# A change to a kernel

A Trainium2 kernel in Tile. Each change is traced through the code before it is run; then its result is given, and at the end why.

## The inputs

From the reference program:

~~~python
D_MODEL = 1024
BATCH = 1
SEQ = 256
DEPTH = 2
N_HEADS = 16
HEAD_DIM = D_MODEL // N_HEADS
D_FF = 4 * D_MODEL
N_MIXERS = 2
N_A_LAYERS = (DEPTH + 1) // 2
N_B_LAYERS = DEPTH // 2
NUM_BUCKETS = 32
MAX_DISTANCE = 128
MOBA_BLOCK = 256
MOBA_TOPK = 3
MOBA_Q_CHUNK = 64
DSA_Q_LORA = 256
DSA_KV_LORA = 256
IDX_HEADS = 8
IDX_DIM = 64
DSA_TOPK_MAX = 256
DSA_Q_CHUNK = 128
DSA_IN_DIM = DSA_Q_LORA + DSA_KV_LORA + IDX_DIM + IDX_HEADS
EPS = 1e-6
NEG = -1e30
CHUNK = 64
Q_BLOCK = 128
NORM_EPS = 1e-6
NEG_INF = -1e30
N_EVEN = (DEPTH + 1) // 2
N_ODD = DEPTH // 2
RWKV_HEAD_DIM = 64
RWKV_WIDTH = D_MODEL // 2
RWKV_HEADS = RWKV_WIDTH // RWKV_HEAD_DIM
DECAY_LORA = 64
ICLR_LORA = 64
GATE_LORA = 160
RWKV_GN_EPS = 1e-5 * RWKV_HEAD_DIM
RWKV_SPLITS = (RWKV_WIDTH, 2 * RWKV_WIDTH, 3 * RWKV_WIDTH,
               3 * RWKV_WIDTH + DECAY_LORA, 3 * RWKV_WIDTH + DECAY_LORA + ICLR_LORA)
RWKV_COLS = 3 * RWKV_WIDTH + DECAY_LORA + ICLR_LORA + GATE_LORA
S5_GROUP = 16
def setup_inputs(seed=0):
    out = dict(first_inputs(seed))
    for name, value in second_inputs(seed + 1).items():
        if name != "x":
            out[name + "_2"] = value
    return out
def setup_inputs(seed=0):
    import zlib
    import numpy as np
    out = dict(_drawn_inputs(seed))
    spreads = {}
    factors = {'norm_xattn_2': 8.0,
     'norm_mem_2': 7.368,
     'xa_q_gain_2': 8.0,
     'xa_k_gain_2': 8.0,
     'rw_k_k_2': 2.722,
     'rw_ln_w_2': 5.502,
     'rw_ln_b_2': 3.686,
     's5_lam_re_2': 200.0,
     's5_b_glu_2': 8.0,
     'da_q_gain_2': 4.968,
     'da_k_gain_2': 5.774,
     'da_lam_q1_2': 8.0,
     'da_lam_q2_2': 2.897,
     'da_lam_k2_2': 3.914,
     'da_sub_gain_2': 3.243,
     'moe_b_router_2': 86.545}
    for name, (base, spread) in spreads.items():
        noise = np.random.default_rng([zlib.crc32(name.encode()), seed]).standard_normal(out[name].shape)
        drawn = base * np.exp(spread * noise) if base else spread * noise
        out[name] = jnp.asarray(drawn.astype(out[name].dtype))
    for name, factor in factors.items():
        out[name] = (out[name] * factor).astype(out[name].dtype)
    return out
~~~

## The kernel

This version passes the check below. Parts that the changes do not touch are left out, as marked.

~~~python
import math
from contextlib import ExitStack
import numpy as np
import concourse.bass as bass
import concourse.tile as tile
from concourse import mybir
F32 = mybir.dt.float32
F32R = mybir.dt.float32r
BF16 = mybir.dt.bfloat16
I32 = mybir.dt.int32
U8 = mybir.dt.uint8
AF = mybir.ActivationFunctionType
OP = mybir.AluOpType
AX = mybir.AxisListType
PSUM = bass.MemoryType.PSUM
# ... lines 16 to 22 stand in the diff
    k, n = w.shape
    return np.ascontiguousarray(w.reshape(k // (128 * kt), kt, 128, n).transpose(0, 2, 1, 3)).reshape(k // (128 * kt), 128, kt * n)
def colv(v):
    return np.ascontiguousarray(np.asarray(v).reshape(-1, 128).T)
# ... lines 27 to 34 left out
def constants():
# ... lines 36 to 46 left out
    mt = np.zeros((7, 128, 128), np.float32)
    for n in range(7):
        b = 1 << n
        mt[n] = (i // (2 * b) == j // (2 * b)) & (i // b % 2 == 1) & (j // b % 2 == 0)
# ... lines 51 to 56 left out
    e8 = np.arange(8)
# ... lines 58 to 72 left out
def host(inp):
# ... lines 74 to 76 left out
    cols = []
# ... lines 78 to 95 left out
    at, parts, where = 0, [], {}
    for n, v in cols:
        p = colv(v)
        where[n] = (at, p.shape[1])
        at += p.shape[1]
        parts.append(p)
    a["cols"] = np.ascontiguousarray(np.concatenate(parts, 1))
    a["rel_bias"] = g["rel_bias"]
    wq = g["moba_w_qkv"][0]
    a["moba_qk"] = t_a(wq[:, :2048])
    a["moba_v"] = t_d(wq[:, 2048:])
# ... lines 107 to 116 stand in the diff
    a["mem"] = g["mem_2"].reshape(2, 128, 1024)
    for i in range(2):
# ... lines 119 to 125 stand in the diff
        w = g[f"moe_w_{n}_2"][0]
        a["moe_" + n] = np.ascontiguousarray(w.reshape(8, 2, 4, 128, 7, 512).transpose(0, 4, 1, 3, 2, 5)).reshape(112, 128, 2048)
    w = g["moe_w_down_2"][0]
# ... lines 129 to 135 stand in the diff
    a["s5_c"] = np.stack([dup(g[f"s5_c_{n}_2"][0].transpose(2, 0, 1)) for n in ("re", "im")], 1)
# ... lines 137 to 143 stand in the diff
    a["ff_g"], a["ff_u"] = t_a(g["ff_w_gate_2"][0]), t_a(g["ff_w_up_2"][0])
    a["ff_d"] = t_d(g["ff_w_down_2"][0])
    w = g["da_w_qkv_2"][0]
    for i, n in enumerate("qkv"):
        a["da_" + n] = t_d(w[:, i * 1024:(i + 1) * 1024])
    a["da_o"] = t_d(g["da_w_o_2"][0])
    a["da_lam"] = np.stack([g[f"da_lam_{n}_2"][0] for n in ("q1", "q2", "k1", "k2")]).reshape(1, 256)
    for i in range(2):
        a[f"mlp_up{i}"] = t_a(g["mlp_w_up"][i])
        a[f"mlp_dn{i}"] = t_d(g["mlp_w_down"][i])
    return a, where
class Net:
    def __init__(self, tc, a, where, es):
        self.tc, self.nc, self.a, self.where = tc, tc.nc, a, where
        p = lambda name, bufs, **k: es.enter_context(tc.tile_pool(name=name, bufs=bufs, **k))
        self.con = p("con", 1)
        self.wp = p("wp", 3)
        self.xp = p("xp", 2)
        self.xt_es = es.enter_context(ExitStack())
        self.sm = p("sm", 3)
        self.ps = p("ps", 4, space=PSUM)
        self.dr = p("dr", 1, space=DRAM)
        self.xtp = self.xt_es.enter_context(tc.tile_pool(name="xt", bufs=2))
        nc = self.nc
        self.ident = self.con.tile([128, 128], F32, name="ident")
        nc.sync.dma_start(self.ident, a["c_ident"])
        nc_cols = a["cols"].shape[1]
        self.cols = self.con.tile([128, nc_cols], F32, name="cols")
        nc.scalar.dma_start(self.cols, a["cols"])
        self.mhalf = self.con.tile([128, 16], F32, name="mhalf")
        nc.vector.memset(self.mhalf, -0.5)
    def col(self, name, i=0, n=1):
        o, _ = self.where[name]
        return self.cols[:, o + i:o + i + n]
    def phase(self, name):
        self.ph = self.tc.tile_pool(name=name, bufs=2)
        return self.ph
    def w(self, src, n=2048):
# ... lines 182 to 192 stand in the diff
        return self.ps.tile([128, 512], F32, name="pt")
    def mm3(self, out, l, r, first, last):
        mm = self.nc.tensor.matmul
        mm(out, l[0], r[0], start=first, stop=False)
        mm(out, l[0], r[1], start=False, stop=False)
        mm(out, l[1], r[0], start=False, stop=last)
    def rstd(self, ss, n, eps, width=2):
        nc = self.nc
        v = self.sm.tile([128, width], F32, name="rstd_v")
# ... lines 202 to 205 left out
    def split(self, ps, hi, lo, scale=None):
        nc = self.nc
        if scale is None:
            nc.scalar.copy(hi, ps)
            nc.vector.tensor_tensor(lo, ps, hi.bitcast(F32), op=OP.subtract)
        else:
            nc.scalar.activation(hi, ps, AF.Copy, scale=scale)
            nc.vector.scalar_tensor_tensor(lo, ps, scale, hi.bitcast(F32), op0=OP.mult, op1=OP.subtract)
    def rms(self, xs, eps=1e-6):
# ... lines 215 to 223 left out
    def norm_t(self, xs, gname, perm=False):
        xn = self.rms(xs)
        hi = self.xtp.tile([128, 8, 256], F32R, name="xhi")
        lo = self.xtp.tile([128, 8, 256], F32R, name="xlo")
        for k2 in range(4):
            p = self.pt()
            for j in range(2):
                k = 2 * k2 + j
                for t in range(2):
# ... lines 233 to 235 left out
                    self.nc.tensor.transpose(o, xn[t][:, k * 128:(k + 1) * 128], self.ident)
            for j in range(2):
                k = 2 * k2 + j
                self.split(p[:, j * 256:j * 256 + 256], hi[:, k], lo[:, k], self.col(gname, k))
        return hi, lo
# ... lines 241 to 251 stand in the diff
    def step_d(self, acc, xt, src, kbase, first, last, kt=2):
        w = self.w(src)
        for k in range(kt):
            for t in range(2):
# ... lines 256 to 262 stand in the diff
        for u in range(n):
            self.step_d(acc, xt, src[u], 2 * u, u == 0, u == n - 1)
        return acc
# ... lines 266 to 292 left out
    def heads16(self, qt, kt, v, mask=None):
# ... lines 294 to 296 left out
        for hp in range(8):
            po = self.pt()
            for hh in range(2):
# ... lines 300 to 304 left out
                L = self.ph.tile([128, 384], F32, name="L")
# ... lines 306 to 309 left out
                P, _ = self.softmax(L, [(0, 128), (128, 256)])
# ... lines 311 to 320 left out
    def softmax(self, L, groups, scaled=True):
# ... lines 322 to 325 left out
        P = self.ph.tile([128, L.shape[1]], F32, name="P")
# ... lines 327 to 336 left out
    def moba(self, xs):
        nc, a = self.nc, self.a
        xt = self.norm_t(xs, "ln_attn0")
        acc = self.proj_d(xt, a["moba_v"])
# ... lines 341 to 348 left out
        at = lambda z: (lambda h: z[(h % 2) * 64:(h % 2) * 64 + 64, h // 2])
        o = self.heads16(at(q), at(k), v)
        return self.residual(xs, self.proj_d(o, a["moba_o"]))
    def dsa(self, xs):
        nc, a, ph = self.nc, self.a, self.ph
        xt = self.norm_t(xs, "ln_attn1")
        acc = [self.acc() for _ in range(2)]
        for u in range(2):
# ... lines 357 to 363 stand in the diff
        for t in range(2):
            o = pi[:, t * 72:t * 72 + 72]
            for k in range(8):
                for j, q in enumerate(xt):
# ... lines 368 to 382 left out
        for j, g in enumerate(("dsa_g_q", "dsa_g_kv")):
            hi = ph.tile([128, 2, 256], F32R, name=f"chi{j}", bufs=1)
            lo = ph.tile([128, 2, 256], F32R, name=f"clo{j}", bufs=1)
# ... lines 386 to 395 left out
        k2 = ph.tile([128, 2, 128], F32, name="k2", bufs=1)
# ... lines 397 to 437 left out
        self.small_a(self.w(a["dsa_uk"]), ckv, 1024, lambda m, p, n: nc.vector.tensor_copy(k[:, m:m + n], p))
        acc = self.open_d()
        self.step_d(acc, ckv, a["dsa_uv"], 0, True, True)
        v = self.token_major(acc)
        at = lambda z: (lambda h: z[(h % 2) * 64:(h % 2) * 64 + 64, h // 2])
        o = self.heads16(at(q), at(k), v, mask)
        return self.residual(xs, self.proj_d(o, a["dsa_o"]))
    def small_a(self, w, xt, n, put):
        for m in range(0, n // 128, 2):
# ... lines 447 to 454 stand in the diff
        for t in range(2):
            y = self.ph.tile([128, 1024], F32, name=f"{name}{t}", bufs=1)
            for c in range(2):
                self.nc.vector.tensor_copy(y[:, c * 512:c * 512 + 512], acc[t][c])
            v.append(y)
        return v
    def mlp(self, xs, i):
# ... lines 462 to 478 stand in the diff
        for t in range(2):
            y = self.xp.tile([128, 1024], F32, name="x", bufs=3)
            self.nc.sync.dma_start(y, self.a["x"][t])
            xs.append(y)
# ... lines 483 to 495 left out
        self.nc.vector.tensor_scalar(t, self.col(name, 0, n), by, None, op0=OP.mult)
# ... lines 497 to 511 left out
    def xattn_kv(self, l):
        nc, a, ph = self.nc, self.a, self.ph
# ... lines 514 to 518 left out
        mt = self.norm_t(ms, f"norm_mem{l}")
# ... lines 520 to 522 left out
    def normed_t(self, acc, gain, name):
        nc, ph = self.nc, self.ph
        y = [ph.tile([128, 1024], F32, name="hn") for _ in range(2)]
        self.head_norm(acc, 256, y)
        hi = ph.tile([128, 8, 256], F32R, name=name + "hi", bufs=1)
        lo = ph.tile([128, 8, 256], F32R, name=name + "lo", bufs=1)
# ... lines 529 to 539 left out
    def xattn(self, xs, l, kv):
        nc, a, ph = self.nc, self.a, self.ph
        xt = self.norm_t(xs, f"norm_xattn{l}")
# ... lines 543 to 546 left out
        for h in range(4):
# ... lines 548 to 551 left out
            P, _ = self.softmax(ps, [(0, 256), (256, 256)])
# ... lines 553 to 563 left out
            self.split(po, f(ohi), f(olo))
        return self.residual(xs, self.proj_d((ohi, olo), a[f"xa_o{l}"]))
    def swiglu(self, xs):
        nc, a, ph = self.nc, self.a, self.ph
# ... lines 568 to 576 stand in the diff
            nc.vector.tensor_tensor(z, s, pu, op=OP.mult)
            hi = ph.tile([128, 2, 256], F32R, name="hhi")
# ... lines 579 to 584 stand in the diff
        l_init = 0.8 - 0.6 * math.exp(-0.3 * 1)
        lv = ph.tile([128, 4, 64], F32, name="lv", bufs=1)
# ... lines 587 to 589 left out
        ls = sm.tile([128, 2], F32, name="ls")
        nc.vector.tensor_reduce(ls, lp, axis=AX.X, op=OP.add)
        le = sm.tile([128, 2], F32, name="le")
# ... lines 593 to 598 left out
        xt = self.norm_t(xs, "norm_mix1")
# ... lines 600 to 614 left out
        for h in range(8):
            Ps = []
            for c in range(2):
# ... lines 618 to 621 left out
                L = ph.tile([128, 384], F32, name="L")
# ... lines 623 to 645 left out
        hi = self.xtp.tile([128, 8, 256], F32R, name="xhi")
        lo = self.xtp.tile([128, 8, 256], F32R, name="xlo")
# ... lines 648 to 655 left out
    def rwkv_in(self, xt, out, tmp):
        nc, a = self.nc, self.a
        names = ["r", "r", "k", "k", "v", "v", "l", "g2"]
        for u in range(8):
            mt = 2 if u < 7 else 1
            if u < 7:
                p = self.proj_a(xt, a["rw_in"][u])
                n = 128
            else:
                w = self.w(a["rw_gd"], 256)
# ... lines 666 to 672 stand in the diff
                nc.scalar.copy(z[0:n, m, 1:257].rearrange("p (c q h) -> p c q h", h=2, q=4), p[0:n, m * 256:m * 256 + 256].rearrange("p (h q c) -> p c q h", h=2, q=4))
            v = z[0:n, 0:mt, 1:257]
            dz = tmp.tile([128, 2, 256], F32, name="dz")
            nc.vector.tensor_tensor(dz[0:n, 0:mt], z[0:n, 0:mt, 0:256], v, op=OP.subtract)
            o = out[names[u]]
            b = 2 * (u % 2) if u < 6 else 0
            for m in range(mt):
                nc.vector.scalar_tensor_tensor(o[0:n, b + m], dz[0:n, m], self.col("rw_mu", 2 * u + m)[0:n], v[:, m], op0=OP.mult, op1=OP.add)
    def rwkv(self, xt, put):
        nc, a, sm, tc = self.nc, self.a, self.sm, self.tc
        mm, tt, ts, stt = nc.tensor.matmul, nc.vector.tensor_tensor, nc.vector.tensor_scalar, nc.vector.scalar_tensor_tensor
# ... lines 684 to 689 left out
        with tc.tile_pool(name="rwm", bufs=1) as pm:
# ... lines 691 to 700 left out
        with tc.tile_pool(name="rwb", bufs=1) as pb:
            r, v, sig = big("r", pb), big("v", pb), big("sig", pb)
            with tc.tile_pool(name="rwa", bufs=1) as pa:
# ... lines 704 to 708 left out
                with tc.tile_pool(name="rwi", bufs=2) as pi:
# ... lines 710 to 728 left out
            with tc.tile_pool(name="rwc", bufs=1) as pc:
# ... lines 730 to 777 left out
        kt, be = k, av
# ... lines 779 to 784 left out
        with tc.tile_pool(name="rwd", bufs=1) as ph:
            self.rwkv_core(ph, AR, kt, be, vt, ktt, btt, fac, mk, lv, lvt, blk, bonus, gv, put)
    def loaded(self, pool, shape, name, src, dt=F32):
        t = pool.tile(shape, dt, name=name, bufs=1)
        self.nc.sync.dma_start(t, src)
        return t
    def rwkv_core(self, ph, AR, kt, be, vt, ktt, btt, fac, mk, lv, lvt, blk, bonus, gv, put):
        nc = self.nc
        mm, tt, ts, stt = nc.tensor.matmul, nc.vector.tensor_tensor, nc.vector.tensor_scalar, nc.vector.scalar_tensor_tensor
# ... lines 794 to 892 left out
        tt, ts, stt = nc.vector.tensor_tensor, nc.vector.tensor_scalar, nc.vector.scalar_tensor_tensor
# ... lines 894 to 905 left out
        ts(q, q, 1.0, None, op0=OP.add)
        e = t("e", I32)
        ts(e, k, 127.0, 8388608.0, op0=OP.add, op1=OP.mult)
        tt(out, q, e.bitcast(F32), op=OP.mult)
# ... lines 910 to 912 left out
        ts, stt = nc.vector.tensor_scalar, nc.vector.scalar_tensor_tensor
# ... lines 914 to 931 left out
        tt = (eng or self.nc.vector).tensor_tensor
# ... lines 933 to 935 left out
        tt(t1, x[0], y[0], op=OP.mult)
        tt(t2, x[1], y[1], op=OP.mult)
        tt(t3, x[0], y[1], op=OP.mult)
        tt(t4, x[1], y[0], op=OP.mult)
        tt(o[0], t1, t2, op=OP.subtract)
        tt(o[1], t3, t4, op=OP.add)
    def s5_pre(self):
        nc, a, tc = self.nc, self.a, self.tc
        tt, ts, stt = nc.vector.tensor_tensor, nc.vector.tensor_scalar, nc.vector.scalar_tensor_tensor
# ... lines 945 to 948 left out
        with tc.tile_pool(name="s5p", bufs=1) as p:
# ... lines 950 to 1027 left out
            with tc.tile_pool(name="s5q", bufs=2) as pq:
# ... lines 1029 to 1062 left out
    def s5(self, xt, put):
        nc, a, tc, ph = self.nc, self.a, self.tc, self.ph
        tt, ts, stt, mm = nc.vector.tensor_tensor, nc.vector.tensor_scalar, nc.vector.scalar_tensor_tensor, nc.tensor.matmul
        fl = lambda z: z.rearrange("p g n -> p (g n)")
        tab = [self.loaded(ph, [128, 1024], f"tab{i}", self.dR[i]) for i in range(3)]
        co, si, rho = tab
        sw = self.loaded(ph, [128, 128], "sw", a["c_swap"])
        acc = [self.acc() for _ in range(2)]
        for u in range(2):
            w = self.w(a["s5_in"][u])
# ... lines 1073 to 1079 stand in the diff
        U = ph.tile([128, 32, 32], F32, name="U")
        nc.vector.transpose(fl(U), ui.rearrange("p g h j -> p (g h j)"))
        X = ph.tile([128, 1024], F32, name="X")
# ... lines 1083 to 1126 left out
        hi = ph.tile([128, 4, 256], F32R, name="yhi")
        lo = ph.tile([128, 4, 256], F32R, name="ylo")
        order = lambda z: z.rearrange("p (c q h) -> p h q c", h=2, q=4)
        for m in range(4):
            ps = self.pt()
            for h in range(2):
                nc.tensor.transpose(ps[:, h * 128:h * 128 + 128], yt[:, h, 8 * m:8 * m + 8].rearrange("p g j -> p (g j)"), self.ident)
            for h in range(2):
                nc.scalar.copy(order(yf[:, m])[:, h], ps[:, h * 128:h * 128 + 128].rearrange("p (q c) -> p q c", q=4))
            self.split(yf[:, m], hi[:, m], lo[:, m])
        w = self.w(a["s5_glu"])
        for m in range(0, 4, 2):
            ps = self.pt()
# ... lines 1140 to 1147 stand in the diff
    def hybrid(self, xs):
        nc, tc = self.nc, self.tc
        f4 = lambda z: z.rearrange("p a b -> p (a b)")
        xt = self.norm_t(xs, "norm_mix0", True)
        hi = self.xtp.tile([128, 8, 256], F32R, name="xhi")
        lo = self.xtp.tile([128, 8, 256], F32R, name="xlo")
        def put(base):
            def f(g, z):
                o = slice(base + 2 * g, base + 2 * g + 2)
                self.split(f4(z), f4(hi[:, o]), f4(lo[:, o]))
            return f
        with tc.tile_pool(name="rw", bufs=1) as self.ph:
            self.rwkv(xt, put(0))
        with tc.tile_pool(name="s5", bufs=1) as self.ph:
            mark("s5_main")
            self.s5(xt, put(4))
        mark("hy_out")
        return self.residual(xs, self.proj_d((hi, lo), self.a["hy_o"]))
    def moe(self, xs, out):
        nc, a, tc, ph, sm = self.nc, self.a, self.tc, self.ph, self.sm
        tt, ts, stt, mm = nc.vector.tensor_tensor, nc.vector.tensor_scalar, nc.vector.scalar_tensor_tensor, nc.tensor.matmul
        gb = self.loaded(ph, [128, 1024], "gb", a["gffn"].to_broadcast([128, 1024]))
        wr = self.loaded(ph, [128, 8, 8], "wr", a["moe_r"].rearrange("p (k e) -> p k e", k=8))
        br = self.loaded(ph, [128, 8], "br", a["moe_b"].to_broadcast([128, 8]))
        tri = self.loaded(ph, [128, 2, 128], "tri", a["c_tri"].rearrange("p (a b) -> p a b", a=2))
        ltri = self.loaded(ph, [128, 8, 8], "ltri", a["c_ltri"].rearrange("p (a b) -> p a b", a=8))
        e8 = self.loaded(ph, [128, 8], "e8", a["c_e8"])
        iota = self.loaded(ph, [128, 256], "iota", a["c_iota"])
        hh = ph.tile([128, 2, 1024], F32R, name="hh")
        hl = ph.tile([128, 2, 1024], F32R, name="hl")
        hn = self.rms(xs)
        for t in range(2):
            tt(hn[t], hn[t], gb, op=OP.mult)
            self.split(hn[t], hh[:, t], hl[:, t])
        lg = ph.tile([128, 2, 8], F32, name="lg")
        pl = self.acc()
        for t in range(2):
            ht = ph.tile([128, 8, 128], F32, name="ht")
            for k2 in range(2):
                p = self.pt()
                for j in range(4):
                    k = 4 * k2 + j
                    nc.tensor.transpose(p[:, j * 128:j * 128 + 128], hn[t][:, k * 128:k * 128 + 128], self.ident)
                nc.scalar.copy(ht[:, 4 * k2:4 * k2 + 4], p.rearrange("p (j c) -> p j c", j=4))
            for k in range(8):
                mm(pl[:, t * 8:t * 8 + 8], ht[:, k], wr[:, k], start=k == 0, stop=k == 7)
        tt(lg, pl[:, 0:16].rearrange("p (t e) -> p t e", t=2), br.unsqueeze(1).to_broadcast([128, 2, 8]), op=OP.add)
        n8 = lambda name, n=2: ph.tile([128, n, 8], F32, name=name)
        def ranks(v, n, name):
            x = v.unsqueeze(2).to_broadcast([128, n, 8, 8])
            y = v.unsqueeze(3).to_broadcast([128, n, 8, 8])
            g1 = ph.tile([128, n, 8, 8], F32, name=name + "g")
# ... lines 1200 to 1209 left out
        sel, s0, s1 = n8("sel"), n8("s0"), n8("s1")
        ts(sel, rk, 2.0, None, op0=OP.is_lt)
        ts(s0, rk, 0.0, None, op0=OP.is_equal)
        ts(s1, rk, 1.0, None, op0=OP.is_equal)
# ... lines 1214 to 1224 left out
        tt(w, w, wz.unsqueeze(2).to_broadcast([128, 2, 2]), op=OP.mult)
        gate = n8("gate")
        tt(gate, s0, w[:, :, 0:1].to_broadcast([128, 2, 8]), op=OP.mult)
        tt(tmp, s1, w[:, :, 1:2].to_broadcast([128, 2, 8]), op=OP.mult)
        tt(gate, gate, tmp, op=OP.add)
        pp = self.acc()
        mm(pp[:, 0:8], tri[:, 0], sel[:, 0], start=True, stop=True)
        mm(pp[:, 8:16], tri[:, 1], sel[:, 0], start=True, stop=False)
        mm(pp[:, 8:16], tri[:, 0], sel[:, 1], start=False, stop=True)
        mm(pp[:, 16:24], tri[:, 1], sel[:, 0], start=True, stop=False)
        mm(pp[:, 16:24], tri[:, 1], sel[:, 1], start=False, stop=True)
        pos, cnt = n8("pos"), n8("cnt", 1)
        nc.vector.tensor_copy(pos, pp[:, 0:16].rearrange("p (t e) -> p t e", t=2))
        nc.vector.tensor_copy(cnt, pp[:, 16:24].unsqueeze(1))
        er = ranks(cnt, 1, "er")
        oh = n8("oh", 8)
        tt(oh, er.to_broadcast([128, 8, 8]), e8.unsqueeze(2).to_broadcast([128, 8, 8]), op=OP.is_equal)
        pk = ph.tile([128, 8, 8], F32, name="pk")
        def by_rank(v, name):
            n = v.shape[1]
            r = n8(name, n)
            for t in range(n):
                tt(pk, oh, v[:, t:t + 1].to_broadcast([128, 8, 8]), op=OP.mult)
                nc.vector.tensor_reduce(r[:, t], pk, axis=AX.X, op=OP.add)
            return r
        selr, posr, gater = by_rank(sel, "selr"), by_rank(pos, "posr"), by_rank(gate, "gater")
        cntr, idr = by_rank(cnt, "cntr"), by_rank(e8.unsqueeze(1), "idr")
        ints = ph.tile([128, 2, 8], I32, name="ints")
        nc.vector.tensor_copy(ints[:, 0:1], idr)
        nc.vector.tensor_copy(ints[:, 1:2], cntr)
        ids = [nc.sync.value_load(ints[0:1, 0, r:r + 1], min_val=0, max_val=7) for r in range(8)]
        def onehot(o, r, t, base, n):
            if base:
                sh = sm.tile([128, 1], F32, name="sh")
                ts(sh, posr[:, t, r:r + 1], -float(base), None, op0=OP.add)
            else:
                sh = posr[:, t, r:r + 1]
            ts(o, iota[:, 0:n], sh, selr[:, t, r:r + 1], op0=OP.is_equal, op1=OP.mult)
        acc_out = ph.tile([128, 2, 1024], F32, name="acco")
        for t in range(2):
            nc.vector.tensor_copy(acc_out[:, t], xs[t])
        def gather(groups):
            OH = ph.tile([128, 2, 256], F32R, name="OH", bufs=2)
            for t in range(2):
                at = 0
                for r, base, n in groups:
                    onehot(OH[:, t, at:at + n], r, t, base, n)
                    at += n
            xg = [ph.tile([128, 8, 256], F32R, name="xg" + n, bufs=2) for n in "hl"]
            for src, dst, cp in ((hh, xg[0], nc.scalar.copy), (hl, xg[1], nc.vector.tensor_copy)):
                for k2 in range(4):
                    p = self.pt()
                    for j in range(2):
# ... lines 1278 to 1284 stand in the diff
                    nc.tensor.transpose(p[:, s * 256 + t * 128:s * 256 + t * 128 + 128], OH[:, t, s * 128:s * 128 + 128].bitcast(F32), self.ident)
            nc.vector.tensor_copy(OT, p.rearrange("p (s t) -> p s t", s=2))
            return xg, OT
        def scatter(y, OT, s, r):
            yh = ph.tile([128, 2, 512], F32R, name="yh")
            yl = ph.tile([128, 2, 512], F32R, name="yl")
            for c in range(2):
                self.split(y[c], yh[:, c], yl[:, c])
            for t in range(2):
                for c in range(2):
                    p = self.pt()
                    l = OT[:, s, t * 128:t * 128 + 128]
                    mm(p, l, yh[:, c], start=True, stop=False)
                    mm(p, l, yl[:, c], start=False, stop=True)
                    o = acc_out[:, t, c * 512:c * 512 + 512]
# ... lines 1300 to 1306 stand in the diff
            tt(z, s, pu, op=OP.mult)
# ... lines 1308 to 1388 stand in the diff
MARK = None
def mark(name):
    if MARK:
        MARK(name)
def program(tc, a, where, out):
    with ExitStack() as es:
        n = Net(tc, a, where, es)
        pool = lambda name, bufs=2: tc.tile_pool(name=name, bufs=bufs)
        xs = n.load_x()
        with pool("bias") as n.ph:
            mark("t5_bias")
# ... lines 1400 to 1418 left out
        xs = n.hybrid(xs)
# ... lines 1420 to 1447 left out
~~~

## The check

Each version is built for the chip and then run in the instruction-level simulator with its race detector on. The run must end, and the outputs must be finite and agree with the reference within bounds. A version can fail by a data race, a semaphore race, a deadlock, NaN or inf, wrong values, a read of memory that it has not written, or a refusal by the build. The simulator fills memory that was never written with NaN and refuses most reads of bytes that still belong to an earlier tile. Tile gives a tile its slot at its first write; tiles of one tag take their slots in the order in which the code first writes them, while other ready work may be reordered; a deadlock over slots is found when the kernel is built.

## Change 1, to the kernel above

~~~diff
--- before.py
+++ after.py
@@ -16,7 +16,10 @@
 DRAM = bass.MemoryType.DRAM
 NEG = -1e30
 D, S, H = 1024, 256, 16
-def t_a(w, cols=256):
+def t_a(w, mt=2):
+    k, n = w.shape
+    return np.ascontiguousarray(w.reshape(k // 128, 128, n // (128 * mt), mt, 128).transpose(2, 1, 3, 0, 4)).reshape(n // (128 * mt), 128, -1)
+def t_k(w, cols):
     k, n = w.shape
     return np.ascontiguousarray(w.reshape(k // 128, 128, n // cols, cols).transpose(2, 1, 0, 3)).reshape(n // cols, 128, -1)
 def t_d(w, kt=2):
@@ -107,10 +110,10 @@
     a["moba_o"] = t_d(g["moba_w_o"][0])
     w = g["dsa_w_in"][0]
     a["dsa_in"] = t_d(w[:, :512], 4)
-    a["dsa_ix"] = t_a(w[:, 512:], 72)[0]
-    a["dsa_uq"] = t_d(g["dsa_w_uq"][0])[0]
-    a["dsa_qi"] = t_d(g["dsa_w_qi"][0])[0]
-    a["dsa_uk"] = t_d(np.ascontiguousarray(g["dsa_w_uk"][0].transpose(2, 0, 1)).reshape(256, 1024))[0]
+    a["dsa_ix"] = t_k(w[:, 512:], 72)[0]
+    a["dsa_uq"] = t_a(g["dsa_w_uq"][0], 8)[0]
+    a["dsa_qi"] = t_a(g["dsa_w_qi"][0], 4)[0]
+    a["dsa_uk"] = t_a(np.ascontiguousarray(g["dsa_w_uk"][0].transpose(2, 0, 1)).reshape(256, 1024), 8)[0]
     a["dsa_uv"] = t_d(np.ascontiguousarray(g["dsa_w_uv"][0].transpose(1, 0, 2)).reshape(256, 1024))[0]
     a["dsa_o"] = t_d(g["dsa_w_o"][0])
     a["gfin"] = g["final_norm"].reshape(1, 1024)
@@ -119,7 +122,7 @@
         w = g["xa_w_kv_2"][i]
         a[f"xa_k{i}"], a[f"xa_v{i}"] = t_d(w[:, :1024]), t_d(w[:, 1024:])
         a[f"xa_q{i}"], a[f"xa_o{i}"] = t_d(g["xa_w_q_2"][i]), t_d(g["xa_w_o_2"][i])
-    a["moe_r"] = t_a(g["moe_w_router_2"][0], 8)[0]
+    a["moe_r"] = t_k(g["moe_w_router_2"][0], 8)[0]
     a["moe_b"] = g["moe_b_router_2"]
     a["gffn"] = g["norm_ffn_2"][1:2]
     for n in ("gate", "up"):
@@ -129,7 +132,7 @@
     a["moe_down"] = np.ascontiguousarray(w.reshape(8, 14, 2, 128, 1024).transpose(0, 1, 3, 2, 4)).reshape(112, 128, 2048)
     w = g["hy_w_in_2"][0]
     a["rw_in"] = t_a(w[:, :1792])
-    a["rw_gd"] = t_a(w[:, 1792:1824], 32)[0]
+    a["rw_gd"] = t_k(w[:, 1792:1824], 32)[0]
     a["s5_in"] = t_d(w[:, 1824:], 4)
     dup = lambda v: np.concatenate([v, v], 0)
     a["s5_b"] = np.stack([dup(g[f"s5_b_{n}_2"][0].transpose(1, 0, 2)) for n in ("re", "im")], 1)
@@ -137,7 +140,7 @@
     a["s5_lam"] = np.stack([dup(g[f"s5_lam_{n}_2"][0].T) for n in ("re", "im")], 1)
     a["s5_dt"] = g["s5_log_dt_2"]
     a["s5_d"] = np.tile(g["s5_d_2"][0].reshape(32, 16).T, (8, 1))
-    a["s5_glu"] = t_d(g["s5_w_glu_2"][0], 4)[0]
+    a["s5_glu"] = t_a(g["s5_w_glu_2"][0], 4)[0]
     a["rw_wa"] = np.concatenate([g["rw_w_up_2"][0], g["rw_a_up_2"][0]], 0)
     a["rw_g1"], a["rw_g2"] = np.ascontiguousarray(g["rw_g_up_2"][0][:128]), np.ascontiguousarray(g["rw_g_up_2"][0][128:])
     a["hy_o"] = t_d(g["hy_w_out_2"][0])
@@ -182,11 +185,16 @@
         nc = self.nc
         raw = self.wp.tile([128, 2048], F32, name="raw", bufs=4)
         nc.sync.dma_start(raw[:, :n], src)
-        hi = self.wp.tile([128, 2048], F32R, name="hi")
-        nc.scalar.copy(hi[:, :n], raw[:, :n])
-        lo = self.wp.tile([128, 2048], F32R, name="lo")
-        nc.vector.tensor_tensor(lo[:, :n], raw[:, :n], hi[:, :n].bitcast(F32), op=OP.subtract)
-        return hi, lo
+        his, los = [], []
+        for o in range(0, n, 1024):
+            c = min(1024, n - o)
+            hi = self.wp.tile([128, 1024], F32R, name="hi", bufs=6)
+            nc.scalar.copy(hi[:, :c], raw[:, o:o + c])
+            lo = self.wp.tile([128, 1024], F32R, name="lo", bufs=6)
+            nc.vector.tensor_tensor(lo[:, :c], raw[:, o:o + c], hi[:, :c].bitcast(F32), op=OP.subtract)
+            his.append(hi)
+            los.append(lo)
+        return lambda o, c: [z[o // 1024][:, o % 1024:o % 1024 + c] for z in (his, los)]
     def acc(self):
         return self.ps.tile([128, 512], F32, name="acc")
     def pt(self):
@@ -241,11 +249,9 @@
     def proj_a(self, xt, src, kt=8, mt=2):
         w = self.w(src, kt * mt * 128)
         p = self.pt()
-        cols = mt * 128
         for m in range(mt):
             for k in range(kt):
-                o = k * cols + m * 128
-                self.mm3(p[:, m * 256:(m + 1) * 256], [q[:, o:o + 128] for q in w], [q[:, k] for q in xt], k == 0, k == kt - 1)
+                self.mm3(p[:, m * 256:(m + 1) * 256], w((m * kt + k) * 128, 128), [q[:, k] for q in xt], k == 0, k == kt - 1)
         return p
     def open_d(self):
         return [[self.acc() for _ in range(2)] for _ in range(2)]
@@ -256,7 +262,7 @@
                 l = [q[:, kbase + k, t * 128:(t + 1) * 128] for q in xt]
                 for c in range(2):
                     o = k * 1024 + c * 512
-                    self.mm3(acc[t][c], l, [q[:, o:o + 512] for q in w], first and k == 0, last and k == kt - 1)
+                    self.mm3(acc[t][c], l, w(o, 512), first and k == 0, last and k == kt - 1)
     def proj_d(self, xt, src):
         n = src.shape[0]
         acc = self.open_d()
@@ -357,7 +363,7 @@
             w = self.w(a["dsa_in"][u])
             for k in range(4):
                 for t in range(2):
-                    self.mm3(acc[t], [q[:, 4 * u + k, t * 128:(t + 1) * 128] for q in xt], [q[:, k * 512:k * 512 + 512] for q in w], u + k == 0, u * 4 + k == 7)
+                    self.mm3(acc[t], [q[:, 4 * u + k, t * 128:(t + 1) * 128] for q in xt], w(k * 512, 512), u + k == 0, u * 4 + k == 7)
         wx = ph.tile([128, 8, 72], F32, name="wx", bufs=1)
         nc.sync.dma_start(wx, a["dsa_ix"].rearrange("p (k c) -> p k c", k=8))
         pi = self.pt()
@@ -447,8 +453,7 @@
             p = self.pt()
             for j in range(2):
                 for k in range(2):
-                    o = k * n + (m + j) * 128
-                    self.mm3(p[:, j * 256:(j + 1) * 256], [z[:, o:o + 128] for z in w], [z[:, k] for z in xt], k == 0, k == 1)
+                    self.mm3(p[:, j * 256:(j + 1) * 256], w(((m + j) * 2 + k) * 128, 128), [z[:, k] for z in xt], k == 0, k == 1)
             put(m, p.rearrange("p (m t) -> p m t", m=2), 2)
     def token_major(self, acc, name="v"):
         v = []
@@ -462,17 +467,21 @@
         nc, a = self.nc, self.a
         xt = self.norm_t(xs, f"ln_mlp{i}")
         acc = self.open_d()
-        for u in range(16):
-            p = self.proj_a(xt, a[f"mlp_up{i}"][u])
+        f = lambda z: z.rearrange("p a b -> p (a b)")
+        def down(u, p):
             r = self.ph.tile([128, 512], F32, name="r")
             nc.scalar.activation(r, p, AF.Relu)
             s = self.ph.tile([128, 512], F32, name="s")
             nc.vector.tensor_tensor(s, r, r, op=OP.mult)
             hi = self.ph.tile([128, 2, 256], F32R, name="hhi")
             lo = self.ph.tile([128, 2, 256], F32R, name="hlo")
-            f = lambda z: z.rearrange("p a b -> p (a b)")
             self.split(s, f(hi), f(lo))
             self.step_d(acc, (hi, lo), a[f"mlp_dn{i}"][u], 0, u == 0, u == 15)
+        p = self.proj_a(xt, a[f"mlp_up{i}"][0])
+        for u in range(16):
+            q = self.proj_a(xt, a[f"mlp_up{i}"][u + 1]) if u < 15 else None
+            down(u, p)
+            p = q
         return self.residual(xs, acc)
     def load_x(self):
         xs = []
@@ -568,9 +577,7 @@
         xt = self.norm_t(xs, "norm_ffn0")
         acc = self.open_d()
         f = lambda z: z.rearrange("p a b -> p (a b)")
-        for u in range(11):
-            pg = self.proj_a(xt, a["ff_g"][u])
-            pu = self.proj_a(xt, a["ff_u"][u])
+        def down(u, pg, pu):
             s = ph.tile([128, 512], F32, name="s")
             nc.scalar.activation(s, pg, AF.Silu)
             z = ph.tile([128, 512], F32, name="r")
@@ -579,6 +586,12 @@
             lo = ph.tile([128, 2, 256], F32R, name="hlo")
             self.split(z, f(hi), f(lo))
             self.step_d(acc, (hi, lo), a["ff_d"][u], 0, u == 0, u == 10)
+        g = self.proj_a(xt, a["ff_g"][0])
+        for u in range(11):
+            q = self.proj_a(xt, a["ff_u"][u])
+            h = self.proj_a(xt, a["ff_g"][u + 1]) if u < 10 else None
+            down(u, g, q)
+            g = h
         return self.residual(xs, acc)
     def diff(self, xs):
         nc, a, ph, sm = self.nc, self.a, self.ph, self.sm
@@ -666,7 +679,7 @@
                 p = self.pt()
                 n = 32
                 for k in range(8):
-                    self.mm3(p[0:32, 0:256], [z[:, k * 32:k * 32 + 32] for z in w], [z[:, k] for z in xt], k == 0, k == 7)
+                    self.mm3(p[0:32, 0:256], w(k * 32, 32), [z[:, k] for z in xt], k == 0, k == 7)
             z = tmp.tile([128, 2, 257], F32, name="zs")
             nc.vector.memset(z[0:n, 0:mt, 0:1], 0.0)
             for m in range(mt):
@@ -1073,7 +1086,7 @@
             for k in range(4):
                 for h in range(2):
                     l = [q[:, 4 * u + k, h * 128:h * 128 + 128] for q in xt]
-                    self.mm3(acc[h], l, [q[:, k * 512:k * 512 + 512] for q in w], u + k == 0, u * 4 + k == 7)
+                    self.mm3(acc[h], l, w(k * 512, 512), u + k == 0, u * 4 + k == 7)
         ui = ph.tile([128, 32, 2, 16], F32, name="ui")
         for h in range(2):
             nc.scalar.copy(ui[:, :, h], acc[h].rearrange("p (g j) -> p g j", j=16))
@@ -1140,8 +1153,7 @@
             o = ph.tile([128, 2, 256], F32, name="o")
             for j in range(2):
                 for k in range(4):
-                    c = k * 512 + (m + j) * 128
-                    self.mm3(ps[:, j * 256:j * 256 + 256], [z[:, c:c + 128] for z in w], [hi[:, k], lo[:, k]], k == 0, k == 3)
+                    self.mm3(ps[:, j * 256:j * 256 + 256], w(((m + j) * 4 + k) * 128, 128), [hi[:, k], lo[:, k]], k == 0, k == 3)
                 nc.scalar.activation(o[:, j], ps[:, j * 256:j * 256 + 256], AF.Sigmoid, bias=self.col("s5_b_glu", m + j))
             tt(o, o, yf[:, m:m + 2], op=OP.mult)
             put(m // 2, o)
@@ -1278,7 +1290,7 @@
                         for t in range(2):
                             mm(p[:, j * 256:j * 256 + 256], src[:, t, (2 * k2 + j) * 128:(2 * k2 + j + 1) * 128], OH[:, t], start=t == 0, stop=t == 1)
                     cp(dst[:, 2 * k2:2 * k2 + 2], p.rearrange("p (j c) -> p j c", j=2))
-            OT = ph.tile([128, 2, 256], F32R, name="OT", bufs=3)
+            OT = ph.tile([128, 2, 256], F32R, name="OT", bufs=4)
             p = self.pt()
             for s in range(2):
                 for t in range(2):
@@ -1300,7 +1312,7 @@
                     stt(o, p, gater[:, t, r:r + 1], o, op0=OP.mult, op1=OP.add)
         def unit(name, r, i):
             return self.w(a["moe_" + name][bass.ds(ids[r] * 14 + i, 1)].rearrange("o p c -> (o p) c"))
-        def act(pg, pu, width):
+        def act(pg, pu):
             s = ph.tile([128, 512], F32, name="s", bufs=2)
             nc.scalar.activation(s, pg, AF.Silu)
             z = ph.tile([128, 512], F32, name="z", bufs=2)
@@ -1308,81 +1320,113 @@
             return z
         hparts = lambda: [ph.tile([128, 4, 128], F32R, name="hT" + n, bufs=2) for n in "hl"]
         f3 = lambda z: z.rearrange("p a b -> p (a b)")
-        def narrow(r, xg, s, f, acc):
-            ps = []
-            for n in ("gate", "up"):
+        class Narrow:
+            def __init__(me, r, f, xg, s, acc):
+                me.r, me.f, me.xg, me.s, me.acc = r, f, xg, s, acc
+            def col(me, n):
                 p = self.pt()
+                x = me.xg()
                 for u in range(2):
-                    w = unit(n, r, 2 * f + u)
+                    w = unit(n, me.r, 2 * me.f + u)
                     for k in range(4):
-                        self.mm3(p, [q[:, 4 * u + k, s * 128:s * 128 + 128] for q in xg], [q[:, k * 512:k * 512 + 512] for q in w], u + k == 0, u * 4 + k == 7)
-                ps.append(p)
-            z = act(ps[0], ps[1], 512)
-            p = self.pt()
-            for j in range(4):
-                nc.tensor.transpose(p[:, j * 128:j * 128 + 128], z[:, j * 128:j * 128 + 128], self.ident)
-            hT = hparts()
-            self.split(p, f3(hT[0]), f3(hT[1]))
-            for u in range(2):
-                w = unit("down", r, 2 * f + u)
-                for j in range(2):
+                        self.mm3(p, [q[:, 4 * u + k, me.s * 128:me.s * 128 + 128] for q in x], w(k * 512, 512), u + k == 0, u * 4 + k == 7)
+                return p
+            def gate(me):
+                me.pg = me.col("gate")
+            def up(me):
+                me.pu = me.col("up")
+            def down(me):
+                f = me.f
+                if f == 0:
+                    me.acc[:] = [self.acc() for _ in range(2)]
+                z = act(me.pg, me.pu)
+                p = self.pt()
+                for j in range(4):
+                    nc.tensor.transpose(p[:, j * 128:j * 128 + 128], z[:, j * 128:j * 128 + 128], self.ident)
+                hT = hparts()
+                self.split(p, f3(hT[0]), f3(hT[1]))
+                for u in range(2):
+                    w = unit("down", me.r, 2 * f + u)
+                    for j in range(2):
+                        for c in range(2):
+                            self.mm3(me.acc[c], [q[:, 2 * u + j] for q in hT], w(j * 1024 + c * 512, 512), f + u + j == 0, f == 6 and u + j == 2)
+        class Wide:
+            def __init__(me, f, xg, y):
+                me.f, me.xg, me.y = f, xg, y
+            def col(me, n):
+                ps = [self.pt() for _ in range(2)]
+                for u in range(2):
+                    w = unit(n, 0, 2 * me.f + u)
+                    for k in range(4):
+                        for m in range(4):
+                            x = [q[:, 4 * u + k] for q in me.xg]
+                            o = ps[m // 2][:, (m % 2) * 256:(m % 2) * 256 + 256]
+                            self.mm3(o, w(k * 512 + m * 128, 128), x, u + k == 0 and m % 2 == 0, u + k == 4 and m % 2 == 1)
+                return ps
+            def gate(me):
+                me.pg = me.col("gate")
+            def up(me):
+                me.pu = me.col("up")
+            def down(me):
+                acc = self.open_d()
+                for u in range(2):
+                    z = act(me.pg[u], me.pu[u])
+                    hT = hparts()
+                    self.split(z, f3(hT[0]), f3(hT[1]))
+                    w = unit("down", 0, 2 * me.f + u)
+                    for j in range(2):
+                        for t in range(2):
+                            l = [f3(q)[:, j * 256 + t * 128:j * 256 + t * 128 + 128] for q in hT]
+                            for c in range(2):
+                                self.mm3(acc[t][c], l, w(j * 1024 + c * 512, 512), u + j == 0, u + j == 2)
+                for t in range(2):
                     for c in range(2):
-                        o = j * 1024 + c * 512
-                        self.mm3(acc[c], [q[:, 2 * u + j] for q in hT], [q[:, o:o + 512] for q in w], f + u + j == 0, f == 6 and u + j == 2)
-        def wide(r, xg, f, acc):
-            wg = [unit("gate", r, 2 * f + u) for u in range(2)]
-            wu = [unit("up", r, 2 * f + u) for u in range(2)]
-            for u in range(2):
-                ps = []
-                for w in (wg, wu):
-                    p = self.pt()
-                    for j in range(2):
-                        for k in range(8):
-                            o = (k % 4) * 512 + (2 * u + j) * 128
-                            self.mm3(p[:, j * 256:j * 256 + 256], [q[:, o:o + 128] for q in w[k // 4]], [q[:, k] for q in xg], k == 0, k == 7)
-                    ps.append(p)
-                z = act(ps[0], ps[1], 512)
-                hT = hparts()
-                self.split(z, f3(hT[0]), f3(hT[1]))
-                w = unit("down", r, 2 * f + u)
-                for j in range(2):
-                    for t in range(2):
-                        l = [f3(q)[:, j * 256 + t * 128:j * 256 + t * 128 + 128] for q in hT]
-                        for c in range(2):
-                            o = j * 1024 + c * 512
-                            self.mm3(acc[t][c], l, [q[:, o:o + 512] for q in w], u + j == 0, u + j == 2)
-        mark("experts")
+                        o = me.y[:, t, c * 512:c * 512 + 512]
+                        if me.f == 0:
+                            nc.vector.tensor_copy(o, acc[t][c])
+                        else:
+                            tt(o, o, acc[t][c], op=OP.add)
         x0, OT0 = gather([(0, 0, 256)])
         y0 = ph.tile([128, 2, 1024], F32, name="y0")
-        for f in range(7):
-            acc = self.open_d()
-            wide(0, x0, f, acc)
-            for t in range(2):
-                for c in range(2):
-                    o = y0[:, t, c * 512:c * 512 + 512]
-                    if f == 0:
-                        nc.vector.tensor_copy(o, acc[t][c])
-                    else:
-                        tt(o, o, acc[t][c], op=OP.add)
-        for s in range(2):
-            scatter([y0[:, s, c * 512:c * 512 + 512] for c in range(2)], OT0, s, 0)
-        for grp in ((1, 2), (3, 4), (5, 6), (7, 7)):
-            xg, OT = gather([(r, 0, 128) for r in grp])
-            for s, r in enumerate(grp):
-                if s and r == grp[0]:
-                    continue
-                acc = [self.acc() for _ in range(2)]
-                for f in range(7):
-                    narrow(r, xg, s, f, acc)
-                scatter(acc, OT, s, r)
+        got = {}
+        groups = ((1, 2), (3, 4), (5, 6), (7, 7))
+        def fetch(i):
+            got[i] = gather([(r, 0, 128) for r in groups[i]])
+        fetch(0)
+        items, before, after = [], {}, {}
+        for r in range(1, 8):
+            items.append(Wide(r - 1, x0, y0))
+            acc = []
+            i, s = (r - 1) // 2, (r - 1) % 2
+            if s == 1 or r == 1:
+                before[len(items) + 2] = (lambda i=i: fetch(i + 1)) if r > 1 else None
+            for f in range(7):
+                items.append(Narrow(r, f, (lambda i=i: got[i][0]), s, acc))
+            after[len(items) - 1] = lambda acc=acc, i=i, s=s, r=r: scatter(acc, got[i][1], s, r)
+        last = len(items) - 8
+        after[last] = lambda: [scatter([y0[:, s, c * 512:c * 512 + 512] for c in range(2)], OT0, s, 0) for s in range(2)]
+        for i, it in enumerate(items):
+            if before.get(i):
+                before[i]()
+            it.gate()
+            if i:
+                items[i - 1].down()
+                if i - 1 in after:
+                    after[i - 1]()
+            it.up()
+        items[-1].down()
+        after[len(items) - 1]()
         mark("overflow")
         for r in (1, 2):
             n = nc.values_load(ints[0:1, 1, r:r + 1], min_val=0, max_val=256)
             with tc.If(n > 128):
                 xg, OT = gather([(r, 128, 128), (r, 128, 128)])
-                acc = [self.acc() for _ in range(2)]
+                acc = []
                 for f in range(7):
-                    narrow(r, xg, 0, f, acc)
+                    it = Narrow(r, f, lambda: xg, 0, acc)
+                    it.gate()
+                    it.up()
+                    it.down()
                 scatter(acc, OT, 0, r)
         for t in range(2):
             nc.sync.dma_start(out[t], acc_out[:, t])
~~~

### Trace

1. The hunks in order.
- `t_a` becomes block, partition, m, k, column; `t_k` keeps the old layout.
- `dsa_ix`, `moe_r` and `rw_gd` go to `t_k`. `dsa_uq`, `dsa_qi`, `dsa_uk` and `s5_glu` go to the new `t_a`.
- `w()`: tags `hi` and `lo` become 1024-wide tiles with `bufs=6`; the result is a function of (offset, count).
- `proj_a`, `step_d`, the dsa input, `small_a`, the `rw_gd` branch, the s5 input and the s5 glu get new operand offsets.
- `mlp` and `swiglu`: the next up or gate projection is issued before the current down (tag `pt`).
- `gather`: `OT` goes from 3 to 4 buffers. `OH`, `xgh` and `xgl` stay at `bufs=2`.
- `moe`: `Narrow` and `Wide` items are interleaved, with `before`/`after` hooks for gathers and scatters.
- Overflow: a `Narrow` loop with a fresh `acc` list.

2. Layouts. `t_a` with mt=2 and K=1024 gives columns ordered (m, k, 128), so block (m,k) begins at (m*8+k)*128. `proj_a` reads `w((m * kt + k) * 128, 128)`. First trip: 0. m=1,k=0: 1024, half 1 at 0. Last: 1920, half 1 at 896, ending at 1024. `small_a` with K=256 reads ((m+j)*2+k)*128, matching `t_a(...,8)`; its last block is 15*128=1920. `dsa_qi` is 256 by 512, a single block of 1024 columns; the last offset is 7*128=896. The glu is 512 by 512: ((m+j)*4+k)*128, last 1920. `rw_gd` uses k*32 up to 224 of 256. These indices agree.

3. Does any `w(o, c)` straddle a half? The 512-wide reads start at 0, 512, 1024 and 1536; the 128-wide ones at multiples of 128. None crosses 1024. Bytes per partition: before, 3*8192 for each of `hi` and `lo`; after, 6*4096 for each. Both are 24576. The copy is on ScalarE and the subtract on VectorE as before, SBUF to SBUF. Closed by `z[o // 1024][:, o % 1024:o % 1024 + c]`.

4. `mlp`: at u=0, `p` holds one `pt`, `q` takes a second, and `down(0, p)` reads `p`. `step_d` takes no `pt`. At u=15 `q` is None and `down(15, p)` is last. `swiglu` holds g, q and h, three of four slots; at u=10 h is None. The four `acc` tiles come from `open_d`. Neither can fill the tag.

5. `Wide.col` puts two column groups in one bank. At u=0,k=0,m=0 `start` is true only on the first product; it clears the bits of the bank. At m=1 `start` is false and the bits of columns 256..511 are clear, so the product overwrites. The Trainium skill's PSUM page gives this idiom: `first_mm` only on the first matmul in the bank, groups on disjoint columns. For m=2 and 3 the same holds in `ps[1]`. `u + k == 4` occurs only at u=1,k=3. The data columns k*512+m*128 match the `moe_gate` layout. The values are sound.

6. Schedule indices. For r=1 the Wide is item 0 and the Narrows are 1..7. For r=2 the Wide is 8 and the Narrows are 9..15. The last Wide is item 48, which is `len(items) - 8` with 56 items. Hooks: at r=1 `before[3]` is None; at r=2, s=1, i=0, after appending the Wide, `len(items)` is 9, so `before[11]` is `fetch(1)`. At r=4 it is `before[27]` = `fetch(2)`, at r=6 `before[43]` = `fetch(3)`. Each `got[i]` is defined before its first user in code order (`got[1]` first used by item 17). No missing name.

7. `acc` slots. The last Narrow of r=1 is item 7; its `down` and the scatter are traced at i=8. `Wide.down` of item 8 is traced at i=9 and opens four `acc` tiles, after the scatter has read the two of r=1. Narrow f=0 of r=2 takes its two at i=10, after the Wide evacuates its four into `y0`. Four buffers suffice.

8. `pt` around a Wide: item 8 holds two `pg` and two `pu` tiles; item 9's gate wants a fifth. Is that a cycle? The two `act` calls of `Wide.down` need only `s` and `z` (ScalarE and VectorE work), and they free `pg[0]` and `pu[0]`. No other `pt` tile comes first in tag order. The gate then runs. Closed by `z = act(me.pg[u], me.pu[u])`.

9. How many `xg` pairs are live at i=11? The line is `xg = [ph.tile([128, 8, 256], F32R, name="xg" + n, bufs=2) for n in "hl"]`.
- `x0` is the first, from `gather([(0, 0, 256)])`. Its readers are every `Wide(r - 1, x0, y0)`, the last being item 48.
- `got[0]` is the second, from `fetch(0)`. Its readers are the Narrows of r=1 and r=2, through `x = me.xg()`, up to item 15.
- `got[1]` is the third, from `fetch(1)` at i=11.
Two slots, three pairs. The first write of the third `xgh` must wait until `got[0]` is released, after the gate and up matmuls of items 11..15.

10. Can items 11..15 run first? `fetch(1)` is traced before `it.gate()` of item 11. The gather writes `pt` tiles: four for `hh`, four for `hl`, one for `OT`, nine in all. Each of the first eight is freed only by `cp(dst[:, 2 * k2:2 * k2 + 2], ...)`, which writes the new `xgh` or `xgl`. Suppose item 10's `act` runs early and frees its `pg` and `pu`, leaving all four `pt` slots free. The four `hh` products then fill them, and their copies wait for `xgh`. The `hl` products, the `OT` tile and the `p = self.pt()` of item 11's gate all come later in the same tag. Item 11 cannot obtain a slot ahead of them, because tiles of one tag are first written in code order.

11. The cycle: `xgh` copy of `got[1]` waits for `got[0]`'s release; that waits for matmuls of items 11..15; those write `pt` tiles behind the gather's; those wait for `pt` slots; those wait for the `xgh` copy. Reordering other ready work opens nothing, since the gather needs nine `pt` tiles and the tag has four. `OH` is not the obstacle: its third tile can take the slot of the finished gather for `x0`. `OT` with four holds OT0, got[0] and got[1] with one to spare. Only `xgh`/`xgl` fell short. In the old code `x0` had its last reader before the group loop, so two pairs were enough.

12. Remaining places. `OT` grows by 2048 bytes per partition; the whole pool total cannot be formed, since lines are left out. `after[48]` scatters `y0` once item 48's down has added into it. The overflow loop builds its `acc` list at f=0 and passes it filled to `scatter`. `Narrow` and `Wide` methods reach `self` by closure. Nothing earlier fails here.

13. Weighing. The value paths, the weight layouts and the shared PSUM bank hold. The slot cycle on `xgh` and `pt` at `before[11]` holds on every schedule and is found when the kernel is built, before any value is computed. A space refusal from the extra `OT` slot is only possible. The forecast is a deadlock over slots.

Verdict before the run: it deadlocks (chance of passing: 4 in 100).

### Result

The version deadlocked.

~~~text
DeadlockException: Deadlock detected!
Tile OH_21315 (needed by I-21316, InstTensorScalarPtr from kernel.py::1274) is waiting for a slot of tag 'OH' (without tag= or offset=, a tile's tag is its name) of pool 'moe' (bufs=2); all of that tag's slots are held by OH_15667, OH_18491.
Tile xgh_15672 (needed by I-15679, InstTensorCopy from kernel.py::1292) is waiting for a slot of tag 'xgh' (without tag= or offset=, a tile's tag is its name) of pool 'moe' (bufs=2); all of that tag's slots are held by xgh_13599, xgh_13662.
Tile hi_15811 (needed by I-15812, InstTensorCopy from kernel.py::192) is waiting for a slot of tag 'hi' (without tag= or offset=, a tile's tag is its name) of pool 'wp' (bufs=6); all of that tag's slots are held by hi_15732, hi_15736, hi_15754, hi_15758, hi_15789, hi_15793.
Tile pt_15698 (needed by I-15699, InstMatmult from kernel.py::1291) is waiting for a slot of tag 'pt' (without tag= or offset=, a tile's tag is its name) of pool 'ps' (bufs=4); all of that tag's slots are held by pt_15674, pt_15680, pt_15686, pt_15692.
Tile raw_15899 (needed by I-15900, InstDMACopy from kernel.py::187) is waiting for a slot of tag 'raw' (without tag= or offset=, a tile's tag is its name) of pool 'wp' (bufs=4); all of that tag's slots are held by raw_15809, raw_15832, raw_15854, raw_15877.
If the tiles on a line above must be live at the same time, raise bufs= for their tag or give some of them another tag.
  line 1488, in kernel: with tile.TileContext(nc) as tc:
~~~

## Trying a fix

Steps 9 to 11 found it. xgh_13599 and xgh_13662 are the pairs of x0 and got[0]; xgh_15672 is fetch(1)'s, and pt_15674 to pt_15692 are its four uncopied hh products. A repair must trace each fetch after its predecessor's last reader; the hook's offset does that without more space.

~~~diff
--- before.py
+++ after.py
@@ -1400,5 +1400,5 @@
             i, s = (r - 1) // 2, (r - 1) % 2
             if s == 1 or r == 1:
-                before[len(items) + 2] = (lambda i=i: fetch(i + 1)) if r > 1 else None
+                before[len(items) + 7] = (lambda i=i: fetch(i + 1)) if r > 1 else None
             for f in range(7):
                 items.append(Narrow(r, f, (lambda i=i: got[i][0]), s, acc))
~~~

The fetches move to items 16, 32 and 48, after the last up of items 15, 31 and 47, so old pairs can be released, and before items 17, 33 and 49 read new ones. Item 15's two pt tiles free through its act, so nine gather tiles can cycle. No bytes are added. A hidden value fault in the untested Wide bank sharing remains the main risk, along with another slot cycle, but passing is likely. Chance of passing: 83 in 100.

The patched version passed the check.

The pass confirms that tracing each fetch after the last `up` on the old pair cures the fault for the check; the patched version was not run on a chip. The interleaving stays, but a fetch now stands one item before its first reader, not six. "A repair must trace each fetch after its predecessor's last reader" is too strong: a third `xg` slot, if space allowed, would hold all three pairs.

## Why change 1 failed

The deciding rule is the one stated with the check: tiles of one tag are first written in code order. The gather of `fetch(1)` needs nine `pt` tiles from four slots, and its copies out of the first four wait for the `xgh` slot. It therefore holds back every later `pt` tile, the releasing readers' tiles among them. Before the change, the `wide` loop ended before the group loop, so `x0` was no longer read when the second group's pair was written.

On a chip. The build stops while the instructions are being ordered, so no program exists and nothing reaches a chip.

The trace in hindsight. The forecast of a deadlock was right; steps 9 to 11 decided it and hold. The message also confirms step 11 on `OH`: the third tile, `OH_15667`, did get a slot. The pass of the patched version settles the space doubt of steps 12 and 13, since the fourth `OT` slot is still there. It also agrees with the layout and PSUM findings of steps 2 and 5, which the first run could not test. Step 2 leans on left-out calls for `dsa_uq` and `dsa_qi`. Whether the inputs reach the overflow branch is not shown.

To carry over. When a loop is interleaved with another so that a tile read by the first stays live through the second, count the live tiles of its tag at each prefetch point. Then check whether the prefetch, before its own tile has a slot, can use up the slots of a tag that the releasing readers need later.
